# A change to a kernel

A Trainium2 kernel in raw Bass. Each change is traced through the code before it is run; then its result is given, and at the end why.

## The inputs

From the reference program:

~~~python
D_MODEL = 1024
BATCH = 1
SEQ = 1024
DEPTH = 1
D_MIX = D_MODEL
HY_WIDTH = D_MIX // 4
LRU_WIDTH = D_MIX // 4
MLA_HEADS = 8
MLA_V_DIM = (D_MIX - HY_WIDTH - LRU_WIDTH) // MLA_HEADS
MLA_NOPE_DIM = MLA_V_DIM
MLA_ROPE_DIM = MLA_V_DIM // 2
MLA_KV_LORA = 4 * MLA_V_DIM
MLA_Q_LORA = 12 * MLA_V_DIM
ROPE_THETA = 10000.0
Q_BLOCK = 128
HY_ORDER = 2
HY_SHORT_CONV = 3
HY_POS_EMB = 33
HY_FILTER_FFN = 64
HY_FAST_DECAY = 0.3
HY_SLOW_DECAY = 1.5
HY_DECAY_TARGET = 1e-2
LRU_BLOCKS = 4
LRU_BLOCK_WIDTH = LRU_WIDTH // LRU_BLOCKS
LRU_CONV = 4
LRU_C = 8.0
N_EXPERTS = 16
EC_CAPACITY_FACTOR = 2
EXPERT_FF = D_MODEL
EPS = 1e-5
IN_SIZES = [(HY_ORDER + 1) * HY_WIDTH, LRU_WIDTH, LRU_WIDTH, MLA_Q_LORA, MLA_KV_LORA, MLA_ROPE_DIM]
N_IN = sum(IN_SIZES)
IN_SPLITS = [int(v) for v in np.cumsum(IN_SIZES)[:-1]]
kernel_name = "hybrid_hyena_rglru_mla_ecmoe_encoder"
F32 = jnp.float32
~~~

The reference program's inputs, by name, type and shape:

~~~text
x: float32 [1, 1024, 1024]
ln_in_g: float32 [1024]
ln_in_b: float32 [1024]
w_in: float32 [1, 1024, 2336]
hy_conv_w: float32 [1, 3, 768]
hy_conv_b: float32 [1, 768]
hy_ffn_w1: float32 [1, 33, 64]
hy_ffn_b1: float32 [1, 64]
hy_sin_f1: float32 [1, 64]
hy_ffn_w2: float32 [1, 64, 64]
hy_ffn_b2: float32 [1, 64]
hy_sin_f2: float32 [1, 64]
hy_ffn_w3: float32 [1, 64, 1024]
hy_skip: float32 [1, 2, 256]
lru_conv_w: float32 [1, 4, 256]
lru_conv_b: float32 [1, 256]
lru_wa: float32 [1, 2, 4, 64, 64]
lru_ba: float32 [1, 2, 256]
lru_wx: float32 [1, 2, 4, 64, 64]
lru_bx: float32 [1, 2, 256]
lru_lambda: float32 [1, 2, 256]
mla_q_norm_g: float32 [1, 768]
mla_w_uq: float32 [1, 768, 768]
mla_kv_norm_g: float32 [1, 256]
mla_w_ukv: float32 [1, 256, 1024]
group_norm_g: float32 [1, 1024]
w_out: float32 [1, 1024, 1024]
ln_mix_g: float32 [1, 1024]
ln_mix_b: float32 [1, 1024]
router_w: float32 [1, 1024, 16]
exp_w_gate: float32 [1, 16, 1024, 1024]
exp_w_up: float32 [1, 16, 1024, 1024]
exp_w_down: float32 [1, 16, 1024, 1024]
ln_ffn_g: float32 [1, 1024]
ln_ffn_b: float32 [1, 1024]
~~~

## The kernel

This version passes the check below. Parts that the changes do not touch are left out, as marked.

~~~python
import numpy as np
import concourse.bass as bass
from concourse import mybir
from contextlib import ExitStack
F32 = mybir.dt.float32
F32R = mybir.dt.float32r
U32 = mybir.dt.uint32
ALU = mybir.AluOpType
ACT = mybir.ActivationFunctionType
AX = mybir.AxisListType
P = 128
D = 1024
T = 1024
KT = D // P
TT = T // P
HALF = 512
HYW = D // 4
LRW = D // 4
NH, DV, DR = 8, 64, 32
DQ = DV + DR
QL, KVL = 12 * DV, 4 * DV
FFN, POS = 64, 33
NE, CAP = 16, 2 * T // 16
NE2 = 32 + NE
NIN = 3 * HYW + 2 * LRW + QL + KVL + DR
EPS = 1e-5
ALPHA = 2.0 ** 0.25
SCALE = float(DQ) ** -0.5
LRU_C = 8.0
MAGIC = 1.5 * 2.0 ** 23
TWO_PI_HI = 6.28125
TWO_PI_LO = 2.0 * np.pi - 6.28125
PI_IN = 3.1415925
C_HYW, C_HYB, C_LRW, C_LRB = 0, 18, 24, 32
C_BA, C_BX, C_LAM, C_QG, C_KVG = 34, 38, 42, 46, 52
C_GN, C_LG, C_LB, N_PAR = 54, 62, 70, 78
def shape_constants():
    f32 = np.float32
    tab = np.zeros((P, 352), f32)
    tab[:, 0:128] = np.eye(P)
    tab[:, 128:256] = 1.0
    for i in range(DR // 2):
        tab[DV + DR // 2 + i, 256 + DV + i] = 1.0
        tab[DV + i, 256 + DV + DR // 2 + i] = 1.0
    order = np.concatenate([np.arange(0, T, 2), np.arange(1, T, 2)])
    t = np.linspace(0.0, 1.0, T, dtype=f32)[:, None]
    bands = (POS - 1) // 2
    freqs = np.linspace(1e-4, bands - 1, bands, dtype=f32)[None, :]
    ang = (f32(2.0 * np.pi) * np.arange(T, dtype=f32)[:, None] * freqs / f32(T)).astype(f32)
    a64 = ang.astype(np.float64)
    z = np.concatenate([t, np.cos(a64), -np.sin(a64)], axis=-1).astype(f32)
    lo, hi = np.log(1e-2) / 1.5, np.log(1e-2) / 0.3
    deltas = np.abs(np.linspace(lo, hi, HYW, dtype=f32))
    window = np.exp((-t * deltas[None, :]).astype(np.float64)).astype(f32)
    j = np.arange(HALF)
    w = np.pi * (2 * j + 1) / (2.0 * T)
    fall = np.concatenate([w, np.pi - w])
    n = order[:, None]
    tau = (np.arange(HALF) + 0.5)[:, None]
    inv = 1.0 / T
    rope = 10000.0 ** (-np.arange(0, DR, 2, dtype=f32) / f32(DR))
    rang = (np.arange(T, dtype=f32)[:, None] * rope.astype(f32)[None, :]).astype(np.float64).T
    out = {
        "c_tab": tab, "c_pos": z[order].T, "c_win": window[order],
        "c_fc": np.cos(n * w), "c_fs": np.sin(n * w),
        "c_dc": np.cos(tau * fall), "c_ds": np.sin(tau * fall),
        "c_ic": (np.cos(tau * fall) * inv).T, "c_is": (np.sin(tau * fall) * inv).T,
        "c_cos": np.concatenate([np.cos(rang), np.cos(rang)]),
        "c_sin": np.concatenate([-np.sin(rang), np.sin(rang)]),
    }
    return {k: np.ascontiguousarray(v, dtype=f32) for k, v in out.items()}
def encoder(nc, A, out):
    ctx = ExitStack()
    with ctx:
        def sem(name):
            return ctx.enter_context(nc.semaphore(name))
        WORDS, ARENA_AT = 53200, 16512
        arena = nc.alloc_sbuf_tensor_at("arena", [P, WORDS], F32, offset=ARENA_AT)
        psum = ctx.enter_context(nc.psum_tensor("psum", [P, 8 * HALF], F32))
        def mem(at, *dims, p0=0, p1=P):
            n = int(np.prod(dims))
            assert at + n <= WORDS
            return shaped(arena[p0:p1, at:at + n], dims)
# ... lines 84 to 91 left out
        def parts(at, *dims, p1=P):
            n = int(np.prod(dims))
            both = nc.alloc_sbuf_tensor_at(f"split_at_{at}_{dims[-1]}", [P, 2 * n], F32R, offset=ARENA_AT + 4 * at)
            return shaped(both[0:p1, 0:n], dims), shaped(both[0:p1, n:2 * n], dims), shaped(both[0:p1, 0:n].bitcast(F32), dims)
        def bank(b, n=1, p0=0, p1=P):
            return psum[p0:p1, HALF * b:HALF * (b + n)]
        def dram(name, shape):
            return nc.dram_tensor(name, shape, F32, kind="Internal").ap()
        xhat_dram = dram("xhat_scratch", [T, D])
        x1_dram = dram("x1_scratch", [T, D])
        acc_dram = dram("acc_scratch", [T, D])
        ident, ones, rot = mem(0, 128), mem(128, 128), mem(256, 96, p1=DQ)
        par = mem(352, 80)
        w1, w2 = mem(432, FFN, p1=POS), mem(496, FFN, p1=FFN)
        fpar = mem(560, 4, p1=FFN)
# ... lines 107 to 151 left out
        rb, rb_lru = mem(5072, T), mem(8144, T)
        cos_t, sin_t = mem(6096, T), mem(7120, T)
        hs = mem(17360, 2, T)
        la, lx, lt = mem(19408, 2, T), mem(21456, 2, T), mem(23504, 2, T)
        ld = mem(25552, T)
        lruw = mem(52176, 8, 128)
        wuq = mem(26576, 6, NH * DQ)
        wukv = mem(31184, 2, 1024)
        cq, ckv = mem(39888, 6, T), mem(46032, 2, T)
        kr = mem(48080, T, p1=DQ)
        sq = mem(49104, T)
        yT_hy = mem(50128, 2, T)
        yT_lru = hs
        v_at, o_at = mem(9168, TT, NH * DV), mem(13264, TT, NH * DV)
        qh, kh = mem(33744, 2, T), mem(35792, 2, T)
        rtmp, rtmp2 = mem(37840, T), mem(25552, T)
        p_at, pT = mem(19408, 2, T), mem(21456, 2, T)
        yT_at = mem(23504, 4, T)
        wout = mem(976, KT, D)
        gin, bin_ = mem(9168, D), mem(10192, D)
# ... lines 172 to 177 left out
        WC, WS = 12, 3
# ... lines 179 to 186 left out
        s_par, s_wint, s_fmat = sem("params_ld"), sem("window_ld"), sem("filter_mats_ld")
# ... lines 188 to 194 left out
        s_pj, s_pja, s_pjv = sem("proj_psum"), sem("proj_read_act"), sem("proj_read_dve")
# ... lines 196 to 200 left out
        s_zero, s_lw, s_spa, s_spv = sem("zeroed"), sem("lru_w_ld"), sem("softplus_exp"), sem("softplus_done")
        s_gmm, s_gact, s_lact, s_lv, s_hsg = sem("gates_psum"), sem("gates_read"), sem("lru_act"), sem("lru_dve"), sem("lru_gated")
        s_sq, s_ssq, s_rsd, s_rb = sem("squares"), sem("squares_summed"), sem("rms_root"), sem("rms_applied")
        s_mw, s_rope, s_krm, s_kro = sem("mla_w_ld"), sem("rope_ld"), sem("kr_partner_psum"), sem("kr_roped")
        s_vmm, s_va, s_vv = sem("v_psum"), sem("v_copied_act"), sem("v_copied_dve")
        s_hp, s_hpa, s_hpv = sem("head_proj_psum"), sem("head_proj_act"), sem("head_proj_dve")
        s_qk, s_nm, s_exp, s_tr = sem("scores_psum"), sem("neg_max"), sem("exp_done"), sem("probs_turned")
        s_pta, s_ptv, s_pv, s_ov = sem("probsT_act"), sem("probsT_dve"), sem("pv_psum"), sem("o_done")
        s_osd, s_on, s_oT, s_oc = sem("o_root"), sem("o_normed"), sem("o_turned"), sem("yT_at_done")
# ... lines 210 to 226 left out
        def links(eng, chain):
            count = [0]
            def link(ins):
                count[0] += 1
                ins.then_inc(chain, 1)
                eng.wait_ge(chain, count[0])
            return link
        def tokens(ap):
            return ap.rearrange("(t p) d -> p t d", p=P)
        def rows(ap):
            return ap.rearrange("(k p) n -> p k n", p=P)
        def flat(ap3):
            return ap3.rearrange("p a b -> p (a b)")
        def reverse(m, a, b):
            return u_hy[:, m, T - 1 - a:T - 1 - b:-1]
# ... lines 242 to 245 left out
        PROJ = ([(P * m, P) for m in range(10)] + [(KV0 + P * m, P) for m in range(2)] + [(KR0, DR)]
                + [(CQ0 + P * m, P) for m in range(6)])
        N_HY, I_LR, I_LG, I_KV, I_KR, I_CQ = 6, 6, 8, 10, 12, 13
        CHUNKS = [(256 * c, 256) for c in range(5)] + [(KV0, 256), (KR0, DR)] + [(CQ0 + 256 * c, 256) for c in range(3)]
        LAST = [1, 3, 5, 7, 9, 11, 12, 14, 16, 18]
        def chunk_of(i):
            return min(c for c in range(len(CHUNKS)) if LAST[c] >= i)
        def proj_bank(i):
            return 2 * (i % 2) if i < N_HY else 6 if i < I_LG else 4 + 2 * (i % 2)
        def proj_before(i):
            return max([j for j in range(i) if proj_bank(j) == proj_bank(i)], default=None)
        def dve_reads(i):
            return sum(j not in (I_LG, I_LG + 1, I_KR) for j in range(i + 1))
        def act_read(i):
            if i in (I_KV, I_KV + 1):
                return s_sq, i - I_KV + 1
            return (s_sq, i - I_CQ + 3) if i >= I_CQ else (s_pja, min(i, I_KV) + 1)
        block = ctx.enter_context(nc.Block())
        @block.sync
        def _(sp):
            sp.dma_start(mem(0, 352), A["c_tab"]).then_inc(s_par, 16)
            for at, src in ((C_HYW, A["hy_conv_w"][0].rearrange("k (m p) -> (k m) p", p=P)),
                            (C_HYB, A["hy_conv_b"][0].rearrange("(m p) -> m p", p=P)),
                            (C_LRW, A["lru_conv_w"][0].rearrange("k (m p) -> (k m) p", p=P)),
# ... lines 270 to 298 left out
            def load_w(c):
                c0, w = CHUNKS[c]
                if c >= 3:
                    sp.wait_ge(s_pj, LAST[c - 3] + 1)
                sp.dma_start(win_w[:, c % 3, :, 0:w], w_in[:, :, c0:c0 + w]).then_inc(s_w[c % 3], 16)
# ... lines 304 to 306 left out
            for dst, name in ((dc, "c_dc"), (ds_, "c_ds"), (ic, "c_ic"), (is_, "c_is")):
                sp.dma_start(dst, rows(A[name])).then_inc(s_dmat, 16)
            sp.wait_ge(s_sin, 4)
            sp.dma_start(skipb, A["hy_skip"][0].partition_broadcast(P)).then_inc(s_dmat, 16)
            load_w(3)
            load_w(4)
            sp.wait_ge(s_inv, 8)
            sp.dma_start(wuq, rows(A["mla_w_uq"][0])).then_inc(s_mw, 16)
            sp.dma_start(wukv, rows(A["mla_w_ukv"][0])).then_inc(s_mw, 16)
            sp.wait_ge(s_z, 8)
            sp.dma_start(cos_t[DV:DQ, :], A["c_cos"]).then_inc(s_rope, 16)
            sp.dma_start(sin_t[DV:DQ, :], A["c_sin"]).then_inc(s_rope, 16)
            load_w(5)
            sp.wait_ge(s_zero, 1)
            for d in range(2):
                for g, name in enumerate(("lru_wa", "lru_wx")):
# ... lines 323 to 325 left out
                                         A[name][0, d, 2 * c + b]).then_inc(s_lw, 16)
            for c in range(6, len(CHUNKS)):
                load_w(c)
            sp.wait_ge(s_hpv, 2 * NH)
            sp.wait_ge(s_hpa, 4 * NH)
            sp.dma_start(wout, rows(A["w_out"][0])).then_inc(s_wo, 16)
            sp.wait_ge(s_pv, NH * TT)
            for dst, src in ((gin, A["ln_in_g"]), (bin_, A["ln_in_b"]), (gmix, A["ln_mix_g"][0]), (bmix, A["ln_mix_b"][0])):
                sp.dma_start(dst, src.partition_broadcast(P)).then_inc(s_gb, 16)
            for i in range(2):
                sp.dma_start(xres[:, i, :], xh_tok[:, i, :]).then_inc(s_xh[i], 16)
# ... lines 337 to 372 left out
        def _(pool):
            link = links(pool, s_pool)
            pool.memset(eps, EPS).then_inc(s_eps, 1)
            for nt in range(8):
                pool.wait_ge(s_hw, nt + 1)
                fwd, bwd = hw[:, nt % 2, 0:HALF], hw[:, nt % 2, HALF:]
                if nt == 0:
                    link(pool.memset(bwd[0:1, :], 0.0))
                pool.tensor_tensor(hf[:, nt, 0, :], fwd, bwd, ALU.add)
                pool.tensor_tensor(hf[:, nt, 1, :], fwd, bwd, ALU.subtract).then_inc(s_hab, 1)
            pool.wait_ge(s_z, 8)
            pool.memset(lruw, 0.0).then_inc(s_zero, 1)
            pool.memset(kr[0:DV, :], 0.0).then_inc(s_zero, 1)
            pool.wait_ge(s_gb, 64)
            for i in range(TT):
                res = xres[:, i % 2, :]
                pool.wait_ge(s_xh[i % 2], 16 * (i // 2 + 1))
                link(pool.tensor_tensor(res, res, gin, ALU.mult))
                pool.tensor_tensor(res, res, bin_, ALU.add).then_inc(s_res, 1)
            def gather(e, slot):
                copied, col = 2 * e + 2, slice(e, e + 1) if isinstance(e, int) else bass.ds(e, 1)
                pool.tensor_copy(idx_e[:, slot:slot + 1], idx_t[:, col]).then_inc(s_ie, 1)
                pool.tensor_copy(gate_e[:, slot:slot + 1], gate_t[:, col]).then_inc(s_ie, 1)
                pool.wait_ge(s_ie, copied)
                if not isinstance(e, int):
                    pool.tensor_tensor(idle[:, 0:1], eps, eps, ALU.add)
                pool.indirect_dma_start(xe[:, slot, :], None, x1_dram,
                                        bass.IndirectOffsetOnAxis(ap=idx_e[:, slot:slot + 1], axis=0)).then_inc(s_xe[slot], 16)
            def scatter(e, slot):
                pool.wait_ge(s_yea, e + 1)
                pool.wait_ge(s_yev, e + 1)
                if not isinstance(e, int):
                    pool.tensor_tensor(idle[:, 1:2], eps, eps, ALU.add)
                pool.indirect_dma_start(acc_dram, bass.IndirectOffsetOnAxis(ap=idx_e[:, slot:slot + 1], axis=0),
                                        ye[:, slot, :], None, compute_op=ALU.add).then_inc(s_sc, 16)
            for i in range(2):
                pool.wait_ge(s_x1st[i], 16 * TT // 2)
                pool.wait_ge(s_acst[i], 16 * TT // 2)
            pool.wait_ge(s_idxc, 1)
            gather(0, 0)
            gather(1, 1)
            scatter(0, 0)
            pool.wait_ge(s_sc, 16)
            gather(2, 0)
            scatter(1, 1)
            with pool.Fori(2, NE - 2, 2) as e:
                for n, slot in ((e, 0), (e + 1, 1)):
                    pool.wait_ge(s_sc, 16 * n)
                    pool.wait_ge(s_xep, 2 * n + 2)
                    gather(n + 1, 1 - slot)
                    scatter(n, slot)
            pool.wait_ge(s_sc, 16 * (NE - 2))
            gather(NE - 1, 1)
            scatter(NE - 2, 0)
            pool.wait_ge(s_sc, 16 * (NE - 1))
            scatter(NE - 1, 1)
        @block.scalar
        def _(act):
# ... lines 431 to 437 left out
            def in_root(i):
                act.wait_ge(s_st, i + 1)
                a(sd[:, i % 2:i % 2 + 1], mv[:, i % 2, 1:2], ACT.Sqrt, bias=eps).then_inc(s_sd, 1)
# ... lines 441 to 504 left out
            def gates(q):
                la_, lx_, lt_ = la[:, q % 2, :], lx[:, q % 2, :], lt[:, q % 2, :]
                if q == 0:
                    act.wait_ge(s_spv, 1)
                if q >= 2:
                    act.wait_ge(s_lv, 2 * (q - 1))
                for j in range(2):
                    act.wait_ge(s_gmm, 2 * q + j + 1)
                    h = slice(HALF * j, HALF * j + HALF)
                    a(lx_[:, h], bank(1), ACT.Sigmoid, bias=par[:, C_BX + q:C_BX + q + 1])
                    a(lt_[:, h], bank(0), ACT.Sigmoid, bias=par[:, C_BA + q:C_BA + q + 1]).then_inc(s_gact, 1)
                act.wait_ge(s_gact, 2 * q + 2)
                a(la_, lt_, ACT.Exp, scale=nsp8[:, q:q + 1])
                a(lt_, lt_, ACT.Tanh, scale=sp8[:, q:q + 1]).then_inc(s_lact, 1)
                act.wait_ge(s_lv, 2 * q + 1)
                a(lt_, lt_, ACT.Sqrt, scale=2.0).then_inc(s_lact, 1)
            def squares(i, n):
                act.wait_ge(s_pj, i + 1)
                if n:
                    act.wait_ge(s_ssq, n)
                a(sq, bank(proj_bank(i), 2), ACT.Square).then_inc(s_sq, 1)
            def rms_root(dst, n, k):
                act.wait_ge(s_ssq, n)
                a(dst, bank(2, 2), ACT.Sqrt, scale=1.0 / k, bias=eps).then_inc(s_rsd, 1)
# ... lines 529 to 540 left out
            for c in range(2, 6):
                squares(I_CQ + c, 2 + c)
            act.wait_ge(s_rb, 1)
            rms_root(rb, 8, QL)
            for c in range(2):
                act.wait_ge(s_hsg, c + 1)
                act.wait_ge(s_ssq, 8 + c)
                a(sq, hs[:, c, :], ACT.Square).then_inc(s_sq, 1)
            rms_root(rb_lru, 10, LRW)
            for t in range(0, TT, 2):
                act.wait_ge(s_vmm, t + 1)
                a(v_at[:, t, :], bank(0), ACT.Copy).then_inc(s_va, 1)
            def head_copy(h, s):
                act.wait_ge(s_hp, 6 * h + s + 1)
                if h >= 2 and s == 0:
                    act.wait_ge(s_qk, TT * (h - 1))
                dst, p1 = (qh, DQ) if s < 2 else (kh, DV)
                a(dst[0:p1, h % 2, HALF * (s % 2):HALF * (s % 2) + HALF], bank(6, p1=p1), ACT.Copy).then_inc(s_hpa, 1)
            def probs_copy(n):
                act.wait_ge(s_tr, 2 * n + 1)
                if n >= 2:
                    act.wait_ge(s_pv, n - 1)
                a(pT[:, n % 2, 0:HALF], bank(4), ACT.Copy).then_inc(s_pta, 1)
            for s in (0, 1, 4, 5):
                head_copy(0, s)
            for n in range(NH * TT):
                h, qt = divmod(n, TT)
                act.wait_ge(s_nm, n + 1)
# ... lines 569 to 571 left out
                  accum_out=rsum[:, n % 4:n % 4 + 1]).then_inc(s_exp, 1)
                if n >= 1:
                    probs_copy(n - 1)
                if h + 1 < NH and qt in (1, 2, 5, 6):
                    head_copy(h + 1, qt - 1)
            probs_copy(NH * TT - 1)
            for t in range(TT):
                act.wait_ge(s_ov, NH * TT - TT + t + 1)
                link(a(sq[:, 0:HALF], o_at[:, t, :], ACT.Square, accum_out=ass[:, t:t + 1]))
                a(asd[:, t:t + 1], ass[:, t:t + 1], ACT.Sqrt, scale=1.0 / (NH * DV), bias=eps).then_inc(s_osd, 1)
            def router_exp(i):
                act.wait_ge(s_rm, i + 1)
# ... lines 584 to 608 left out
            def turned(dst, b, bank_, event, n, done):
                act.wait_ge(event, n)
                a(flat(dst[0])[:, HALF * b:HALF * b + HALF], bank(bank_), ACT.Copy).then_inc(done, 1)
# ... lines 612 to 646 left out
        def _(pe):
# ... lines 648 to 685 left out
            def project(i):
                c = chunk_of(i)
                c0, w = PROJ[i]
                at = c0 - CHUNKS[c][0]
                p0 = DV if i == I_KR else 0
                pe.wait_ge(s_w[c % 3], 16 * (c // 3 + 1))
                before = proj_before(i)
                if before is not None:
                    pe.wait_ge(*act_read(before))
                    pe.wait_ge(s_pjv, dve_reads(before))
                for k in range(KT):
                    for j in range(2):
                        ins = mm(bank(proj_bank(i) + j, 1, p0, p0 + w), win_w[:, c % 3, k, at:at + w], xT[:, k, HALF * j:HALF * j + HALF],
                                 start=(k == 0), stop=(k == KT - 1))
                ins.then_inc(s_pj, 1)
# ... lines 701 to 755 left out
            def gates(q):
                d, c = divmod(q, 2)
                if q == 0:
                    pe.wait_ge(s_lw, 16 * 16)
                    pe.wait_ge(s_hyc, 2)
                    pe.wait_ge(s_pjv, dve_reads(I_LR + 1))
                for j in range(2):
                    if 2 * q + j:
                        pe.wait_ge(s_gact, 2 * q + j)
                    for g in range(2):
                        ins = mm(bank(g), lruw[:, 4 * d + 2 * g + c, :], xr[:, c, HALF * j:HALF * j + HALF], start=True, stop=True)
                    ins.then_inc(s_gmm, 1)
            def sum_squares(n, first, last):
                if n == 2 or n == 8:
                    pe.wait_ge(s_rsd, 1 if n == 2 else 2)
                pe.wait_ge(s_sq, n + 1)
                for j in range(2):
                    ins = mm(bank(2 + j), ones, sq[:, HALF * j:HALF * j + HALF], start=first, stop=last)
                ins.then_inc(s_ssq, 1)
# ... lines 775 to 779 left out
            sum_squares(1, False, True)
            project(I_KR)
            gates(2)
            pe.wait_ge(*act_read(I_KR))
            pe.wait_ge(s_gact, 6)
            for j in range(2):
                ins = mm(bank(j, p1=DQ), rot, kr[:, HALF * j:HALF * j + HALF], start=True, stop=True)
            ins.then_inc(s_krm, 1)
            project(I_CQ)
            project(I_CQ + 1)
            sum_squares(2, True, False)
            pe.wait_ge(s_kro, 1)
            gates(3)
            for c in range(2, 6):
                project(I_CQ + c)
                sum_squares(1 + c, False, False)
            sum_squares(7, False, True)
            sum_squares(8, True, False)
            sum_squares(9, False, True)
            pe.wait_ge(s_mw, 32)
            pe.wait_ge(s_rb, 1)
            pe.wait_ge(s_gact, 8)
            wv = wukv.rearrange("p k (h n) -> p k h n", h=NH)
            for t in range(TT):
                if t >= 2:
                    pe.wait_ge((s_va, s_vv)[t % 2], t // 2)
                for k in range(2):
                    ins = mm(bank(t % 2), ckv[:, k, P * t:P * t + P], wv[:, k, :, DV:], start=(k == 0), stop=(k == 1))
                ins.then_inc(s_vmm, 1)
            def head_step(h, s):
                if s == 0:
                    if h:
                        pe.wait_ge(s_hpa, 4 * h)
                    else:
                        pe.wait_ge(s_rb, 2)
                        pe.wait_ge(*act_read(len(PROJ) - 1))
                elif s in (1, 2):
                    pe.wait_ge(s_hpa, 4 * h + s)
                elif s in (3, 4):
                    pe.wait_ge(s_hpv, 2 * h + s - 2)
                else:
                    pe.wait_ge(s_hpa, 4 * h + 3)
                h0 = HALF * (s % 2)
                if s < 2:
                    for k in range(6):
                        ins = mm(bank(6, p1=DQ), wuq[:, k, DQ * h:DQ * h + DQ], cq[:, k, h0:h0 + HALF], start=(k == 0), stop=(k == 5))
                elif s < 4:
                    ins = mm(bank(6, p1=DQ), rot, qh[0:DQ, h % 2, h0:h0 + HALF], start=True, stop=True)
                else:
                    for k in range(2):
                        ins = mm(bank(6, p1=DV), wv[:, k, h, 0:DV], ckv[:, k, h0:h0 + HALF], start=(k == 0), stop=(k == 1))
                ins.then_inc(s_hp, 1)
            def scores(n):
                h, qt = divmod(n, TT)
                if qt == 0:
                    pe.wait_ge(s_hpa, 4 * h + 4)
                    pe.wait_ge(s_hpv, 2 * h + 2)
                if n == 0:
                    pe.wait_ge(s_kro, 2)
                    pe.wait_ge(s_rsd, 3)
                    pe.wait_ge(s_va, TT // 2)
                    pe.wait_ge(s_vv, TT // 2)
                if n >= 2:
                    pe.wait_ge(s_exp, n - 1)
                for j in range(2):
                    ins = mm(bank(2 * (n % 2) + j), qh[0:DQ, h % 2, P * qt:P * qt + P], kh[0:DQ, h % 2, HALF * j:HALF * j + HALF], start=True, stop=True)
                ins.then_inc(s_qk, 1)
            def probs_turn(n):
                pe.wait_ge(s_exp, n + 1)
                for b in range(2):
                    if n:
                        pe.wait_ge((s_pta, s_ptv)[b], n)
                    for k in range(4):
                        ins = pe.transpose(bank(4 + b)[:, P * k:P * k + P], p_at[:, n % 2, HALF * b + P * k:HALF * b + P * k + P], ident)
                    ins.then_inc(s_tr, 1)
            def pv(n):
                h = n // TT
                pe.wait_ge(s_pta, n + 1)
                pe.wait_ge(s_ptv, n + 1)
                if n:
                    pe.wait_ge(s_ov, n)
                for k in range(KT):
                    ins = mm(bank(7)[:, DV * (n % 2):DV * (n % 2) + DV], pT[:, n % 2, P * k:P * k + P], v_at[:, k, DV * h:DV * h + DV],
                             start=(k == 0), stop=(k == KT - 1))
                ins.then_inc(s_pv, 1)
            for s in range(6):
                head_step(0, s)
            scores(0)
            N = NH * TT
            for n in range(N):
# ... lines 870 to 872 left out
                probs_turn(n)
                if n:
                    pv(n - 1)
                if h + 1 < NH and qt < 6:
                    head_step(h + 1, qt)
            pv(N - 1)
            for t in range(TT):
                pe.wait_ge(s_on, t + 1)
# ... lines 881 to 985 left out
        def _(v):
# ... lines 987 to 1006 left out
            def norm_rows(x, root, inv, mv_):
                link(v.reciprocal(inv, root))
                return ts(x, x, mv_[:, 0:1], inv, ALU.subtract, ALU.mult)
# ... lines 1010 to 1027 left out
            def by_order(ap):
                return ap.rearrange("p (o c) -> p o c", o=2)
# ... lines 1030 to 1039 left out
            def hy_copy(m):
                v.wait_ge(s_ut, 2 * m + 2)
                v.tensor_copy(g_hy[:, m // 2, :, 1, P * (m % 2):P * (m % 2) + P], bank(5).rearrange("p (i c) -> p i c", i=4)).then_inc(s_utv, 1)
# ... lines 1043 to 1122 left out
            def scan(q):
                d, c = divmod(q, 2)
                la_, lx_, lt_ = la[:, q % 2, :], lx[:, q % 2, :], lt[:, q % 2, :]
                v.wait_ge(s_lact, 2 * q + 1)
                link(ts(ld, lt_, 1.0, None, ALU.add))
                link(v.reciprocal(ld, ld))
                tt(lt_, lt_, ld, ALU.mult).then_inc(s_lv, 1)
                link(tt(lx_, lx_, xr[:, c, :], ALU.mult))
                v.wait_ge(s_lact, 2 * q + 2)
                link(tt(lx_, lx_, lt_, ALU.mult))
                if d == 0:
                    v.tensor_tensor_scan(hs[:, c, :], la_, lx_, 0.0, ALU.mult, ALU.add).then_inc(s_lv, 1)
                else:
                    link(v.tensor_tensor_scan(ld[:, ::-1], la_[:, ::-1], lx_[:, ::-1], 0.0, ALU.mult, ALU.add))
                    v.wait_ge(s_lv, 2 * c + 2)
                    tt(hs[:, c, :], hs[:, c, :], ld, ALU.add).then_inc(s_lv, 1)
                    v.wait_ge(s_lv, 2 * q + 2)
                    tt(hs[:, c, :], hs[:, c, :], gelu[:, c, :], ALU.mult).then_inc(s_hsg, 1)
# ... lines 1141 to 1146 left out
            scan(1)
            v.wait_ge(s_rsd, 1)
            link(v.reciprocal(rb, rb))
            for c in range(2):
                ins = tt(ckv[:, c, :], ckv[:, c, :], rb, ALU.mult)
            ins.then_inc(s_rb, 1)
            v.wait_ge(s_rope, 32)
            v.wait_ge(s_krm, 1)
            tt(rtmp2[DV:DQ, :], bank(0, 2, DV, DQ), sin_t[DV:DQ, :], ALU.mult)
            link(tt(kr[DV:DQ, :], kr[DV:DQ, :], cos_t[DV:DQ, :], ALU.mult))
            tt(kr[DV:DQ, :], kr[DV:DQ, :], rtmp2[DV:DQ, :], ALU.add).then_inc(s_kro, 1)
            v.wait_ge(s_kro, 1)
            scan(2)
            for c in range(6):
                latent(I_CQ + c, cq[:, c, :], par[:, C_QG + c:C_QG + c + 1])
                if c == 1:
                    scan(3)
            v.wait_ge(s_rsd, 2)
            link(v.reciprocal(rb, rb))
            for c in range(6):
                ins = tt(cq[:, c, :], cq[:, c, :], rb, ALU.mult)
            ins.then_inc(s_rb, 1)
            v.wait_ge(s_rsd, 3)
            link(v.reciprocal(rb_lru, rb_lru))
            for c in range(2):
                ins = stt(yT_lru[:, c, :], hs[:, c, :], par[:, C_GN + 2 + c:C_GN + 3 + c], rb_lru, ALU.mult, ALU.mult)
            ins.then_inc(s_rb, 1)
            v.wait_ge(s_pj, len(PROJ))
            v.wait_ge(s_kro, 1)
            for b in range(2):
                ins = v.tensor_copy(kh[DV:DQ, b, :], kr[DV:DQ, :])
            ins.then_inc(s_kro, 1)
            for t in range(1, TT, 2):
                v.wait_ge(s_vmm, t + 1)
                v.tensor_copy(v_at[:, t, :], bank(1)).then_inc(s_vv, 1)
            def rope(h, s):
                hh = slice(HALF * s, HALF * s + HALF)
                q, tmp = qh[DV:DQ, h % 2, hh], rtmp[DV:DQ, hh]
                v.wait_ge(s_hp, 6 * h + 3 + s)
                tt(tmp, bank(6, 1, DV, DQ), sin_t[DV:DQ, hh], ALU.mult)
                link(tt(q, q, cos_t[DV:DQ, hh], ALU.mult))
                tt(q, q, tmp, ALU.add).then_inc(s_hpv, 1)
            def row_max(n):
                v.wait_ge(s_qk, n + 1)
                link(v.tensor_reduce(mx[:, n % 2:n % 2 + 1], bank(2 * (n % 2), 2), AX.X, ALU.max))
                ts(nm[:, n % 2:n % 2 + 1], mx[:, n % 2:n % 2 + 1], -SCALE, None, ALU.mult).then_inc(s_nm, 1)
            def probs_copy(n):
                v.wait_ge(s_tr, 2 * n + 2)
                if n >= 2:
                    v.wait_ge(s_pv, n - 1)
                v.tensor_copy(pT[:, n % 2, HALF:], bank(5)).then_inc(s_ptv, 1)
            def output(n):
                h, qt = divmod(n, TT)
                v.wait_ge(s_pv, n + 1)
                link(v.reciprocal(rinv[:, n % 2:n % 2 + 1], rsum[:, n % 4:n % 4 + 1]))
                ts(o_at[:, qt, DV * h:DV * h + DV], bank(7)[:, DV * (n % 2):DV * (n % 2) + DV], rinv[:, n % 2:n % 2 + 1], None, ALU.mult).then_inc(s_ov, 1)
            rope(0, 0)
            rope(0, 1)
            N = NH * TT
            for n in range(N):
                h, qt = divmod(n, TT)
                row_max(n)
                if n >= 1:
                    probs_copy(n - 1)
                if n >= 2:
                    output(n - 2)
                if h + 1 < NH and qt in (3, 4):
                    rope(h + 1, qt - 3)
            probs_copy(N - 1)
            output(N - 2)
            output(N - 1)
# ... lines 1218 to 1333 left out
_INS = ["x", "ln_in_g", "ln_in_b", "w_in", "hy_conv_w", "hy_conv_b", "hy_ffn_w1", "hy_ffn_b1", "hy_sin_f1",
# ... lines 1335 to 1337 left out
def kernel(**inputs):
# ... lines 1339 to 1346 left out
    aps = {name: nc.dram_tensor(f"in_{name}", a.shape, _mybir.dt.from_np(a.dtype), kind="ExternalInput").ap()
           for name, a in given.items()}
    out = nc.dram_tensor("out_0", (1, T, D), F32, kind="ExternalOutput").ap()
# ... lines 1350 to 1353 left out
~~~

## The check

Each version is built for the chip and then run in the instruction-level simulator with its race detector on. The run must end, and the outputs must be finite and agree with the reference within bounds. A version can fail by a data race, a semaphore race, a deadlock, NaN or inf, wrong values, a read of memory that it has not written, or a refusal by the build. The simulator fills memory that was never written with NaN and refuses most reads of bytes that still belong to an earlier tile.

## Change 1, to the kernel above

~~~diff
--- before.py
+++ after.py
@@ -36,12 +36,9 @@
 C_GN, C_LG, C_LB, N_PAR = 54, 62, 70, 78
 def shape_constants():
     f32 = np.float32
-    tab = np.zeros((P, 352), f32)
-    tab[:, 0:128] = np.eye(P)
-    tab[:, 128:256] = 1.0
-    for i in range(DR // 2):
-        tab[DV + DR // 2 + i, 256 + DV + i] = 1.0
-        tab[DV + i, 256 + DV + DR // 2 + i] = 1.0
+    tab = np.concatenate([np.eye(P), np.ones((P, P))], axis=1)
+    partner = np.arange(P) // DR * DR + (np.arange(P) + DR // 2) % DR
+    rot = np.eye(P)[partner]
     order = np.concatenate([np.arange(0, T, 2), np.arange(1, T, 2)])
     t = np.linspace(0.0, 1.0, T, dtype=f32)[:, None]
     bands = (POS - 1) // 2
@@ -65,8 +62,9 @@
         "c_fc": np.cos(n * w), "c_fs": np.sin(n * w),
         "c_dc": np.cos(tau * fall), "c_ds": np.sin(tau * fall),
         "c_ic": (np.cos(tau * fall) * inv).T, "c_is": (np.sin(tau * fall) * inv).T,
-        "c_cos": np.concatenate([np.cos(rang), np.cos(rang)]),
-        "c_sin": np.concatenate([-np.sin(rang), np.sin(rang)]),
+        "c_rot": rot,
+        "c_cos": np.concatenate([np.cos(rang), np.cos(rang)] * (P // DR)),
+        "c_sin": np.concatenate([-np.sin(rang), np.sin(rang)] * (P // DR)),
     }
     return {k: np.ascontiguousarray(v, dtype=f32) for k, v in out.items()}
 def encoder(nc, A, out):
@@ -100,7 +98,7 @@
         xhat_dram = dram("xhat_scratch", [T, D])
         x1_dram = dram("x1_scratch", [T, D])
         acc_dram = dram("acc_scratch", [T, D])
-        ident, ones, rot = mem(0, 128), mem(128, 128), mem(256, 96, p1=DQ)
+        ident, ones = mem(0, 128), mem(128, 128)
         par = mem(352, 80)
         w1, w2 = mem(432, FFN, p1=POS), mem(496, FFN, p1=FFN)
         fpar = mem(560, 4, p1=FFN)
@@ -155,17 +153,22 @@
         la, lx, lt = mem(19408, 2, T), mem(21456, 2, T), mem(23504, 2, T)
         ld = mem(25552, T)
         lruw = mem(52176, 8, 128)
-        wuq = mem(26576, 6, NH * DQ)
-        wukv = mem(31184, 2, 1024)
+        wq = mem(26576, 6, NH * DV)
+        wqr = mem(29648, 6, NH * DR)
+        wk, wv = mem(31184, 2, NH * DV), mem(32208, 2, NH * DV)
         cq, ckv = mem(39888, 6, T), mem(46032, 2, T)
-        kr = mem(48080, T, p1=DQ)
+        kr = mem(48080, T)
         sq = mem(49104, T)
         yT_hy = mem(50128, 2, T)
         yT_lru = hs
-        v_at, o_at = mem(9168, TT, NH * DV), mem(13264, TT, NH * DV)
-        qh, kh = mem(33744, 2, T), mem(35792, 2, T)
-        rtmp, rtmp2 = mem(37840, T), mem(25552, T)
-        p_at, pT = mem(19408, 2, T), mem(21456, 2, T)
+        v_at, o_at = mem(9168, TT, NH * DV), mem(27600, TT, NH * DV)
+        rot = mem(784, 128)
+        qrope, rtmp, rtmp_k = mem(25552, T), mem(52176, T), mem(25552, T)
+        q_at = [mem(13264, NH // 2, T, p1=DQ), mem(976, NH // 2, T, p1=DQ)]
+        k_at = [mem(19408, NH // 2, T, p1=DV), mem(33744, NH // 2, T, p1=DV)]
+        qs = [parts(23504, T, p1=DQ), parts(39888, T, p1=DQ)]
+        ks = [parts(37840, T, p1=DQ), parts(41936, T, p1=DQ)]
+        pT, p_at = mem(43984, 2, T), mem(46032, 2, T)
         yT_at = mem(23504, 4, T)
         wout = mem(976, KT, D)
         gin, bin_ = mem(9168, D), mem(10192, D)
@@ -203,7 +206,8 @@
         s_sq, s_ssq, s_rsd, s_rb = sem("squares"), sem("squares_summed"), sem("rms_root"), sem("rms_applied")
         s_mw, s_rope, s_krm, s_kro = sem("mla_w_ld"), sem("rope_ld"), sem("kr_partner_psum"), sem("kr_roped")
         s_vmm, s_va, s_vv = sem("v_psum"), sem("v_copied_act"), sem("v_copied_dve")
-        s_hp, s_hpa, s_hpv = sem("head_proj_psum"), sem("head_proj_act"), sem("head_proj_dve")
+        s_hp, s_hpa, s_hpv = sem("heads_psum"), sem("heads_copied_act"), sem("heads_copied_dve")
+        s_qro, s_qkh, s_qkl = sem("queries_roped"), sem("head_high"), sem("head_split")
         s_qk, s_nm, s_exp, s_tr = sem("scores_psum"), sem("neg_max"), sem("exp_done"), sem("probs_turned")
         s_pta, s_ptv, s_pv, s_ov = sem("probsT_act"), sem("probsT_dve"), sem("pv_psum"), sem("o_done")
         s_osd, s_on, s_oT, s_oc = sem("o_root"), sem("o_normed"), sem("o_turned"), sem("yT_at_done")
@@ -260,10 +264,16 @@
             if i in (I_KV, I_KV + 1):
                 return s_sq, i - I_KV + 1
             return (s_sq, i - I_CQ + 3) if i >= I_CQ else (s_pja, min(i, I_KV) + 1)
+        HEADS = [("key", i) for i in range(4)] + [("rope", 0), ("query", 0), ("rope", 1), ("query", 1), ("query", 2), ("query", 3)]
+        U_HEAD0 = HEADS.index(("query", 0))
+        def heads_bank(u):
+            return 4 + 2 * (u % 2)
+        def dve_heads(u):
+            return sum(kind != "rope" for kind, _ in HEADS[:u + 1])
         block = ctx.enter_context(nc.Block())
         @block.sync
         def _(sp):
-            sp.dma_start(mem(0, 352), A["c_tab"]).then_inc(s_par, 16)
+            sp.dma_start(mem(0, 256), A["c_tab"]).then_inc(s_par, 16)
             for at, src in ((C_HYW, A["hy_conv_w"][0].rearrange("k (m p) -> (k m) p", p=P)),
                             (C_HYB, A["hy_conv_b"][0].rearrange("(m p) -> m p", p=P)),
                             (C_LRW, A["lru_conv_w"][0].rearrange("k (m p) -> (k m) p", p=P)),
@@ -311,11 +321,14 @@
             load_w(3)
             load_w(4)
             sp.wait_ge(s_inv, 8)
-            sp.dma_start(wuq, rows(A["mla_w_uq"][0])).then_inc(s_mw, 16)
-            sp.dma_start(wukv, rows(A["mla_w_ukv"][0])).then_inc(s_mw, 16)
+            for dst, name, n_k, d0 in ((wq, "mla_w_uq", 6, 0), (wqr, "mla_w_uq", 6, DV), (wk, "mla_w_ukv", 2, 0), (wv, "mla_w_ukv", 2, DV)):
+                w = dst.shape[2] // NH
+                for k in range(n_k):
+                    src = A[name][0, P * k:P * k + P, :].rearrange("p (h n) -> p h n", h=NH)[:, :, d0:d0 + w]
+                    sp.dma_start(dst[:, k, :].rearrange("p (h n) -> p h n", h=NH), src).then_inc(s_mw, 16)
             sp.wait_ge(s_z, 8)
-            sp.dma_start(cos_t[DV:DQ, :], A["c_cos"]).then_inc(s_rope, 16)
-            sp.dma_start(sin_t[DV:DQ, :], A["c_sin"]).then_inc(s_rope, 16)
+            for dst, name in ((rot, "c_rot"), (cos_t, "c_cos"), (sin_t, "c_sin")):
+                sp.dma_start(dst, A[name]).then_inc(s_rope, 16)
             load_w(5)
             sp.wait_ge(s_zero, 1)
             for d in range(2):
@@ -326,8 +339,7 @@
                                          A[name][0, d, 2 * c + b]).then_inc(s_lw, 16)
             for c in range(6, len(CHUNKS)):
                 load_w(c)
-            sp.wait_ge(s_hpv, 2 * NH)
-            sp.wait_ge(s_hpa, 4 * NH)
+            sp.wait_ge(s_qkl, 2 * NH + 2)
             sp.dma_start(wout, rows(A["w_out"][0])).then_inc(s_wo, 16)
             sp.wait_ge(s_pv, NH * TT)
             for dst, src in ((gin, A["ln_in_g"]), (bin_, A["ln_in_b"]), (gmix, A["ln_mix_g"][0]), (bmix, A["ln_mix_b"][0])):
@@ -382,7 +394,7 @@
                 pool.tensor_tensor(hf[:, nt, 1, :], fwd, bwd, ALU.subtract).then_inc(s_hab, 1)
             pool.wait_ge(s_z, 8)
             pool.memset(lruw, 0.0).then_inc(s_zero, 1)
-            pool.memset(kr[0:DV, :], 0.0).then_inc(s_zero, 1)
+            pool.memset(kr, 0.0).then_inc(s_zero, 1)
             pool.wait_ge(s_gb, 64)
             for i in range(TT):
                 res = xres[:, i % 2, :]
@@ -542,27 +554,48 @@
                 squares(I_CQ + c, 2 + c)
             act.wait_ge(s_rb, 1)
             rms_root(rb, 8, QL)
+            for t in range(0, TT, 2):
+                act.wait_ge(s_vmm, t + 1)
+                a(v_at[:, t, :], bank(0), ACT.Copy).then_inc(s_va, 1)
             for c in range(2):
                 act.wait_ge(s_hsg, c + 1)
                 act.wait_ge(s_ssq, 8 + c)
                 a(sq, hs[:, c, :], ACT.Square).then_inc(s_sq, 1)
             rms_root(rb_lru, 10, LRW)
-            for t in range(0, TT, 2):
-                act.wait_ge(s_vmm, t + 1)
-                a(v_at[:, t, :], bank(0), ACT.Copy).then_inc(s_va, 1)
-            def head_copy(h, s):
-                act.wait_ge(s_hp, 6 * h + s + 1)
-                if h >= 2 and s == 0:
+            def heads_copy(u):
+                act.wait_ge(s_hp, u + 1)
+                kind, i = HEADS[u]
+                if kind == "rope":
+                    if i:
+                        act.wait_ge(s_qro, 1)
+                    dst, src = qrope, bank(heads_bank(u), 2)
+                else:
+                    at = (k_at if kind == "key" else q_at)[i // 2]
+                    dst, src = at[0:DV, 2 * i % 4, :], bank(heads_bank(u), 2, 0, DV)
+                a(dst, src, ACT.Copy).then_inc(s_hpa, 1)
+            def head_high(h, part):
+                if h >= 2:
                     act.wait_ge(s_qk, TT * (h - 1))
-                dst, p1 = (qh, DQ) if s < 2 else (kh, DV)
-                a(dst[0:p1, h % 2, HALF * (s % 2):HALF * (s % 2) + HALF], bank(6, p1=p1), ACT.Copy).then_inc(s_hpa, 1)
+                if part == 0:
+                    a(qs[h % 2][0][0:DQ, :], q_at[h // 4][:, h % 4, :], ACT.Copy).then_inc(s_qkh, 1)
+                else:
+                    a(ks[h % 2][0][0:DV, :], k_at[h // 4][:, h % 4, :], ACT.Copy).then_inc(s_qkh, 1)
+            def rotary_high(slot):
+                a(ks[slot][0][DV:DQ, :], kr[DV:DQ, :], ACT.Copy).then_inc(s_qkh, 1)
             def probs_copy(n):
                 act.wait_ge(s_tr, 2 * n + 1)
                 if n >= 2:
                     act.wait_ge(s_pv, n - 1)
                 a(pT[:, n % 2, 0:HALF], bank(4), ACT.Copy).then_inc(s_pta, 1)
-            for s in (0, 1, 4, 5):
-                head_copy(0, s)
+            for u in range(len(HEADS)):
+                heads_copy(u)
+                if u == U_HEAD0:
+                    act.wait_ge(s_hpv, dve_heads(U_HEAD0))
+                    act.wait_ge(s_pj, len(PROJ))
+                    act.wait_ge(s_qro, 1)
+                    for step in (lambda: head_high(0, 0), lambda: head_high(0, 1), lambda: rotary_high(0)):
+                        step()
+            act.wait_ge(s_hp, len(HEADS))
             for n in range(NH * TT):
                 h, qt = divmod(n, TT)
                 act.wait_ge(s_nm, n + 1)
@@ -572,8 +605,10 @@
                   accum_out=rsum[:, n % 4:n % 4 + 1]).then_inc(s_exp, 1)
                 if n >= 1:
                     probs_copy(n - 1)
-                if h + 1 < NH and qt in (1, 2, 5, 6):
-                    head_copy(h + 1, qt - 1)
+                if n == 0:
+                    rotary_high(1)
+                if h + 1 < NH and qt in (1, 3):
+                    head_high(h + 1, qt // 2)
             probs_copy(NH * TT - 1)
             for t in range(TT):
                 act.wait_ge(s_ov, NH * TT - TT + t + 1)
@@ -780,10 +815,11 @@
             sum_squares(1, False, True)
             project(I_KR)
             gates(2)
+            pe.wait_ge(s_rope, 48)
             pe.wait_ge(*act_read(I_KR))
             pe.wait_ge(s_gact, 6)
             for j in range(2):
-                ins = mm(bank(j, p1=DQ), rot, kr[:, HALF * j:HALF * j + HALF], start=True, stop=True)
+                ins = mm(bank(j), rot, kr[:, HALF * j:HALF * j + HALF], start=True, stop=True)
             ins.then_inc(s_krm, 1)
             project(I_CQ)
             project(I_CQ + 1)
@@ -794,58 +830,63 @@
                 project(I_CQ + c)
                 sum_squares(1 + c, False, False)
             sum_squares(7, False, True)
-            sum_squares(8, True, False)
-            sum_squares(9, False, True)
-            pe.wait_ge(s_mw, 32)
+            pe.wait_ge(s_mw, 16 * 16)
             pe.wait_ge(s_rb, 1)
             pe.wait_ge(s_gact, 8)
-            wv = wukv.rearrange("p k (h n) -> p k h n", h=NH)
             for t in range(TT):
                 if t >= 2:
                     pe.wait_ge((s_va, s_vv)[t % 2], t // 2)
                 for k in range(2):
-                    ins = mm(bank(t % 2), ckv[:, k, P * t:P * t + P], wv[:, k, :, DV:], start=(k == 0), stop=(k == 1))
+                    ins = mm(bank(t % 2), ckv[:, k, P * t:P * t + P], wv[:, k, :], start=(k == 0), stop=(k == 1))
                 ins.then_inc(s_vmm, 1)
-            def head_step(h, s):
-                if s == 0:
-                    if h:
-                        pe.wait_ge(s_hpa, 4 * h)
+            sum_squares(8, True, False)
+            sum_squares(9, False, True)
+            for u, (kind, i) in enumerate(HEADS):
+                if u == 0:
+                    pe.wait_ge(*act_read(len(PROJ) - 1))
+                    pe.wait_ge(s_pjv, dve_reads(len(PROJ) - 1))
+                if u >= 2:
+                    pe.wait_ge(s_hpa, u - 1)
+                    pe.wait_ge(s_hpv, dve_heads(u - 2))
+                if kind == "rope" and i == 0:
+                    pe.wait_ge(s_rb, 2)
+                w, src, n_k = {"key": (wk, ckv, 2), "query": (wq, cq, 6), "rope": (wqr, cq, 6)}[kind]
+                for k in range(n_k):
+                    for j in range(2):
+                        ins = mm(bank(heads_bank(u) + j), w[:, k, P * i:P * i + P], src[:, k, HALF * j:HALF * j + HALF], start=(k == 0), stop=(k == n_k - 1))
+                ins.then_inc(s_hp, 1)
+                if u and HEADS[u - 1][0] == "rope":
+                    r = HEADS[u - 1][1]
+                    pe.wait_ge(s_hpa, u)
+                    if r:
+                        pe.wait_ge(s_qro, r)
                     else:
-                        pe.wait_ge(s_rb, 2)
-                        pe.wait_ge(*act_read(len(PROJ) - 1))
-                elif s in (1, 2):
-                    pe.wait_ge(s_hpa, 4 * h + s)
-                elif s in (3, 4):
-                    pe.wait_ge(s_hpv, 2 * h + s - 2)
-                else:
-                    pe.wait_ge(s_hpa, 4 * h + 3)
-                h0 = HALF * (s % 2)
-                if s < 2:
-                    for k in range(6):
-                        ins = mm(bank(6, p1=DQ), wuq[:, k, DQ * h:DQ * h + DQ], cq[:, k, h0:h0 + HALF], start=(k == 0), stop=(k == 5))
-                elif s < 4:
-                    ins = mm(bank(6, p1=DQ), rot, qh[0:DQ, h % 2, h0:h0 + HALF], start=True, stop=True)
-                else:
-                    for k in range(2):
-                        ins = mm(bank(6, p1=DV), wv[:, k, h, 0:DV], ckv[:, k, h0:h0 + HALF], start=(k == 0), stop=(k == 1))
-                ins.then_inc(s_hp, 1)
+                        pe.wait_ge(s_rsd, 3)
+                    for j in range(2):
+                        ins = mm(bank(2 + j), rot, qrope[:, HALF * j:HALF * j + HALF], start=True, stop=True)
+                    ins.then_inc(s_krm, 1)
             def scores(n):
                 h, qt = divmod(n, TT)
-                if qt == 0:
-                    pe.wait_ge(s_hpa, 4 * h + 4)
-                    pe.wait_ge(s_hpv, 2 * h + 2)
                 if n == 0:
-                    pe.wait_ge(s_kro, 2)
-                    pe.wait_ge(s_rsd, 3)
+                    pe.wait_ge(s_qro, 2)
                     pe.wait_ge(s_va, TT // 2)
                     pe.wait_ge(s_vv, TT // 2)
+                if qt == 0:
+                    pe.wait_ge(s_qkl, 3 if h == 0 else 2 * h + 4)
                 if n >= 2:
                     pe.wait_ge(s_exp, n - 1)
+                q, k = qs[h % 2], ks[h % 2]
                 for j in range(2):
-                    ins = mm(bank(2 * (n % 2) + j), qh[0:DQ, h % 2, P * qt:P * qt + P], kh[0:DQ, h % 2, HALF * j:HALF * j + HALF], start=True, stop=True)
+                    out_, qc, kc = bank(2 * (n % 2) + j), slice(P * qt, P * qt + P), slice(HALF * j, HALF * j + HALF)
+                    mm(out_, q[0][0:DQ, qc], k[0][0:DQ, kc], start=True, stop=False)
+                    mm(out_, q[0][0:DQ, qc], k[1][0:DQ, kc], start=False, stop=False)
+                    ins = mm(out_, q[1][0:DQ, qc], k[0][0:DQ, kc], start=False, stop=True)
                 ins.then_inc(s_qk, 1)
             def probs_turn(n):
                 pe.wait_ge(s_exp, n + 1)
+                if n == 0:
+                    pe.wait_ge(s_hpa, len(HEADS))
+                    pe.wait_ge(s_hpv, dve_heads(len(HEADS) - 1))
                 for b in range(2):
                     if n:
                         pe.wait_ge((s_pta, s_ptv)[b], n)
@@ -862,8 +903,6 @@
                     ins = mm(bank(7)[:, DV * (n % 2):DV * (n % 2) + DV], pT[:, n % 2, P * k:P * k + P], v_at[:, k, DV * h:DV * h + DV],
                              start=(k == 0), stop=(k == KT - 1))
                 ins.then_inc(s_pv, 1)
-            for s in range(6):
-                head_step(0, s)
             scores(0)
             N = NH * TT
             for n in range(N):
@@ -873,8 +912,6 @@
                 probs_turn(n)
                 if n:
                     pv(n - 1)
-                if h + 1 < NH and qt < 6:
-                    head_step(h + 1, qt)
             pv(N - 1)
             for t in range(TT):
                 pe.wait_ge(s_on, t + 1)
@@ -1150,11 +1187,11 @@
             for c in range(2):
                 ins = tt(ckv[:, c, :], ckv[:, c, :], rb, ALU.mult)
             ins.then_inc(s_rb, 1)
-            v.wait_ge(s_rope, 32)
+            v.wait_ge(s_rope, 48)
             v.wait_ge(s_krm, 1)
-            tt(rtmp2[DV:DQ, :], bank(0, 2, DV, DQ), sin_t[DV:DQ, :], ALU.mult)
+            tt(rtmp_k[DV:DQ, :], bank(0, 2, DV, DQ), sin_t[DV:DQ, :], ALU.mult)
             link(tt(kr[DV:DQ, :], kr[DV:DQ, :], cos_t[DV:DQ, :], ALU.mult))
-            tt(kr[DV:DQ, :], kr[DV:DQ, :], rtmp2[DV:DQ, :], ALU.add).then_inc(s_kro, 1)
+            tt(kr[DV:DQ, :], kr[DV:DQ, :], rtmp_k[DV:DQ, :], ALU.add).then_inc(s_kro, 1)
             v.wait_ge(s_kro, 1)
             scan(2)
             for c in range(6):
@@ -1163,29 +1200,55 @@
                     scan(3)
             v.wait_ge(s_rsd, 2)
             link(v.reciprocal(rb, rb))
+            def value_copy(t):
+                v.wait_ge(s_vmm, t + 1)
+                v.tensor_copy(v_at[:, t, :], bank(1)).then_inc(s_vv, 1)
             for c in range(6):
+                if c % 2 == 0:
+                    value_copy(c + 1)
                 ins = tt(cq[:, c, :], cq[:, c, :], rb, ALU.mult)
             ins.then_inc(s_rb, 1)
-            v.wait_ge(s_rsd, 3)
-            link(v.reciprocal(rb_lru, rb_lru))
-            for c in range(2):
-                ins = stt(yT_lru[:, c, :], hs[:, c, :], par[:, C_GN + 2 + c:C_GN + 3 + c], rb_lru, ALU.mult, ALU.mult)
-            ins.then_inc(s_rb, 1)
-            v.wait_ge(s_pj, len(PROJ))
-            v.wait_ge(s_kro, 1)
-            for b in range(2):
-                ins = v.tensor_copy(kh[DV:DQ, b, :], kr[DV:DQ, :])
-            ins.then_inc(s_kro, 1)
-            for t in range(1, TT, 2):
-                v.wait_ge(s_vmm, t + 1)
-                v.tensor_copy(v_at[:, t, :], bank(1)).then_inc(s_vv, 1)
-            def rope(h, s):
-                hh = slice(HALF * s, HALF * s + HALF)
-                q, tmp = qh[DV:DQ, h % 2, hh], rtmp[DV:DQ, hh]
-                v.wait_ge(s_hp, 6 * h + 3 + s)
-                tt(tmp, bank(6, 1, DV, DQ), sin_t[DV:DQ, hh], ALU.mult)
-                link(tt(q, q, cos_t[DV:DQ, hh], ALU.mult))
-                tt(q, q, tmp, ALU.add).then_inc(s_hpv, 1)
+            value_copy(TT - 1)
+            def heads_copy(u):
+                kind, i = HEADS[u]
+                at = (k_at if kind == "key" else q_at)[i // 2]
+                v.wait_ge(s_hp, u + 1)
+                v.tensor_copy(at[0:DV, (2 * i + 1) % 4, :], bank(heads_bank(u), 2, DV, P)).then_inc(s_hpv, 1)
+            def rope(i):
+                v.wait_ge(s_krm, 2 + i)
+                tt(rtmp, bank(2, 2), sin_t, ALU.mult)
+                link(tt(qrope, qrope, cos_t, ALU.mult))
+                for h in range(4):
+                    rows_ = slice(DR * h, DR * h + DR)
+                    ins = tt(q_at[i][DV:DQ, h, :], qrope[rows_, :], rtmp[rows_, :], ALU.add)
+                ins.then_inc(s_qro, 1)
+            def head_low(h, part):
+                v.wait_ge(s_qkh, (1 if h == 0 else 2 * h + 3) + part)
+                if part == 0:
+                    _, lo, hi = qs[h % 2]
+                    tt(lo[0:DQ, :], q_at[h // 4][:, h % 4, :], hi[0:DQ, :], ALU.subtract).then_inc(s_qkl, 1)
+                else:
+                    _, lo, hi = ks[h % 2]
+                    tt(lo[0:DV, :], k_at[h // 4][:, h % 4, :], hi[0:DV, :], ALU.subtract).then_inc(s_qkl, 1)
+            def rotary_low(slot):
+                v.wait_ge(s_qkh, 3 + slot)
+                _, lo, hi = ks[slot]
+                tt(lo[DV:DQ, :], kr[DV:DQ, :], hi[DV:DQ, :], ALU.subtract).then_inc(s_qkl, 1)
+            for u, (kind, i) in enumerate(HEADS):
+                if kind != "rope":
+                    heads_copy(u)
+                if u and HEADS[u - 1][0] == "rope":
+                    rope(HEADS[u - 1][1])
+                if u == 1:
+                    v.wait_ge(s_rsd, 3)
+                    link(v.reciprocal(rb_lru, rb_lru))
+                    for c in range(2):
+                        ins = stt(yT_lru[:, c, :], hs[:, c, :], par[:, C_GN + 2 + c:C_GN + 3 + c], rb_lru, ALU.mult, ALU.mult)
+                    ins.then_inc(s_rb, 1)
+                if u == U_HEAD0 + 1:
+                    head_low(0, 0)
+                    head_low(0, 1)
+                    rotary_low(0)
             def row_max(n):
                 v.wait_ge(s_qk, n + 1)
                 link(v.tensor_reduce(mx[:, n % 2:n % 2 + 1], bank(2 * (n % 2), 2), AX.X, ALU.max))
@@ -1200,8 +1263,6 @@
                 v.wait_ge(s_pv, n + 1)
                 link(v.reciprocal(rinv[:, n % 2:n % 2 + 1], rsum[:, n % 4:n % 4 + 1]))
                 ts(o_at[:, qt, DV * h:DV * h + DV], bank(7)[:, DV * (n % 2):DV * (n % 2) + DV], rinv[:, n % 2:n % 2 + 1], None, ALU.mult).then_inc(s_ov, 1)
-            rope(0, 0)
-            rope(0, 1)
             N = NH * TT
             for n in range(N):
                 h, qt = divmod(n, TT)
@@ -1210,8 +1271,10 @@
                     probs_copy(n - 1)
                 if n >= 2:
                     output(n - 2)
-                if h + 1 < NH and qt in (3, 4):
-                    rope(h + 1, qt - 3)
+                if n == 0:
+                    rotary_low(1)
+                if h + 1 < NH and qt in (2, 4):
+                    head_low(h + 1, qt // 2 - 1)
             probs_copy(N - 1)
             output(N - 2)
             output(N - 1)
~~~

### Trace

1. The hunks in order.
   - Constants: `c_tab` shrinks to 256 columns. A 128x128 `c_rot` is added, and cos/sin are tiled to 128 rows.
   - Layout: `rot` at 784; `wq/wqr/wk/wv`; `kr` on 128 partitions; `q_at`, `k_at`, `qs`, `ks`, `qrope`, `rtmp`; `o_at`, `p_at` and `pT` are moved.
   - Semaphores: `s_qro`, `s_qkh`, `s_qkl` are added. `HEADS` has ten units on banks 4-7.
   - Sync: 16 weight DMAs, 3 rope DMAs, and a new gate for `wout`.
   - Pool: the `kr` memset covers all partitions.
   - Scalar: value copies move earlier; `heads_copy`, `head_high`, `rotary_high` are new.
   - Tensor: value matmuls precede sums 8 and 9; the unit loop and three-matmul scores are new.
   - Vector: the matching copies, `rope(i)` and low halves.

2. Is `rot` still a correct partner swap? `partner` maps p to (p+16) mod 32 within its block, an involution, so `eye[partner]` is symmetric. Output row m is input row partner(m). For `kr`, rows 64..95 swap within themselves. Rows 96..127 are zeros from the wider memset, so K=128 reads no unwritten bytes. The sine rows are -sin on the first 16 and +sin on the next 16 of each block, as before.

3. Weight loads. `w = dst.shape[2] // NH` gives 64, 32, 64, 64. The offsets 0 and DV in rows of 96 and 128 per head pick nope, rope, key and value. The DMAs number 6+6+2+2=16, so `wait_ge(s_mw, 16 * 16)` is the full sum. The span 26576..33232 equals the old one. `s_rope` gets 48, waited by both PE and Vector.

4. Addresses in words.
   - `v_at` 9168..13264, `q_at[0]` ..17360, `hs` ..19408, `k_at[0]` ..23504, `qs[0]` ..25552, `qrope` ..26576.
   - `k_at[1]` 33744..37840, `ks[0]` ..39888, `qs[1]` ..41936, `ks[1]` ..43984, `pT` ..46032, `p_at` ..48080, `kr` ..49104.
   - `rtmp` 52176..53200 ends exactly at WORDS. `q_at[1]` is 976..5072. `o_at` 27600..31696 lies on weights.

5. Can the `kr` memset, now covering rows 64..95, hit the projected `kr`? The line that copies I_KR into `kr` is left out, as is any wait for `s_zero` 2. PE's printed waits directly before `rot` are `s_rope` 48, `act_read(I_KR)` and `s_gact` 6. The old PE read of rows 0..63 also needed `s_zero` 2 ordered somewhere unseen. If that wait precedes the projection or the copy, the wider memset is safe; if it stands only between copy and PE read, it is not. This remains a risk without a printed line deciding it.

6. Value move. PE finishes sum 7, waits `s_rb` 1 and `s_gact` 8, then fills banks 0/1. t=2 needs `s_va` 1 and t=3 needs `s_vv` 1. Vector's `value_copy(1)` follows `s_rsd` 2, which Scalar posts before its value copies. Scalar then squares `hs` (`s_hsg`, `s_ssq` 8, 9); PE's sums 8 and 9 come after the values. Vector interleaves copies 1, 3, 5 with `cq` scaling and does 7 last. No cycle; t=6 and 7 wait for 3 on each side.

7. Does anything overwrite scan data? Scalar's unit 0 writes `la[:,0]`; it has already passed `s_hsg` 2, posted at the end of scan(3). Vector's odd-head copies follow its own scans. `qrope` on `ld` and `qs[0]` on `lt` come later still. `rtmp` on `lruw` is written after `s_krm` 2, which PE posts after gates(3). `xr` and `gelu` addresses are left out, but their printed readers in scan(3) and gates(3) precede every `q_at` write.

8. Units. u=0: bank 4 waits the last projection's Scalar and Vector reads. u=2 waits `s_hpa` 1, `s_hpv` 1. u=4 (rope) waits 3 and 3, plus `s_rb` 2. u=5 puts query 0 in bank 6, then the rotation waits `s_hpa` 5 and `s_rsd` 3 and uses banks 2/3, already read by `rms_root`. u=6 waits 5 and dve_heads(4)=4. u=7 waits 6 and 5, then the second rotation waits `s_hpa` 7 and `s_qro` 1. u=9 waits 8 and 6.
   Scalar's wait before head 0 is `s_hpv` 5, and Vector has done four keys plus query 0 by then. Vector reaches `rope(0)` after copy 5; `s_krm` 2 needs only Scalar's copy 4. At u=6 it waits `s_qkh` 1, 2, 3, which Scalar posts after `s_qro` 1. The chain moves forward.

9. Do Scalar and Vector collide in a PSUM bank? Scalar reads partitions 0..63, Vector 64..127. The Trainium skill's PSUM page says different quadrants of one bank may be accessed at once. Rope units are copied by Scalar alone. No conflict.

10. `qrope` reuse: Scalar's second copy waits `s_qro` 1; that increment follows `s_krm` 2, so PE's read is finished too. In `rope`, the linked `qrope` product orders both products before the four adds, since Vector is strict FIFO and the link waits on the later one. Each add reads both inputs from quadrant h and writes partitions 64..95, so the different-quadrant input hang does not arise. The low-half subtractions also start both inputs together.

11. Split counts. `s_qkl`: 1, 2, 3 for head 0, 4 for the rotary slot 1, then 2h+3 and 2h+4; the total is 18, matching `2 * NH + 2`. `s_qkh` runs alike: `head_low(1,0)` waits 5. Slot 1's rotary rows are high at n=0 after exp(0) and low after row_max(0). scores(8) waits 6, reached at n=4. Middle case h=4: `head_high` waits `s_qk` 24, so head 2 has left slot 0. Last case h=7: scores wait 18. Rotary rows 64..95 survive because the head copies of `ks` touch only 0..63.

12. Score operands. `parts` gives high, low and a float32 view of the high part; `lo = q_at - hi` agrees with that. The three products hi·hi, hi·lo, lo·hi start and stop one group per bank, K=96, N=512. The helper `mm` is left out, but these tiles have the type `parts` already supplies.

13. Attention reuse. `p_at` over `ckv` is guarded by `act.wait_ge(s_hp, len(HEADS))`. `pT` over `cq` follows `s_tr`, hence all PE unit reads. scores(0) waits `s_qro` 2 and all value copies, freeing banks 0-3. `probs_turn(0)` waits all ten `s_hpa` and eight `s_hpv`, freeing 4-7. The `o_at` writes follow `s_pv`, after the weight reads. `wout` over `q_at[1]`, cos and sin waits `s_qkl` 18, after every read. The removed `s_kro` 2 had only the deleted `kh` copies behind it; `kr` reads inherit the first `s_kro` through `s_hpv` and `s_qro`.

14. Moved `o_at` against later loads: `gin` and `bin_` (9168..11216) follow `s_pv` 64 and miss 27600..31696. `yT_at` ends at 27600. The places of `gmix`, `bmix`, `xres`, and of whatever shares 784..912, are left out, so these overlaps cannot be formed.

15. Weighing. Printed counters, banks, quadrants and lifetimes all close. The riskiest access with a printed proof is Scalar overwriting `qrope`, closed by `act.wait_ge(s_qro, 1)`. Open risks are the widened `kr` memset and unseen addresses near 784 and 27600, where a fault would show as a race. The forecast is a pass.

Verdict before the run: it passes the check (chance of passing: 80 in 100).

### Result

The version failed with a data race.

~~~text
RaceCondition: Single-core race (core 0)
READ(arena_49) without proper synchronization with prior op WRITE(arena_49) which is Activation instruction #181, but this READ is only synchronized with Activation instructions through #180.
Prior Instruction I-840 : ACT Activation wait:S[heads_psum]>=6 out=[dt.float32@arena_49_set+13264:[[53200, 64], [1, 1024]]] in=[dt.float32@psum_set+3072:[[4096, 64], [1, 1024]], 0, 1, 0] func=ActivationFunctionType.Copy  update:S[heads_copied_act]++1
Current Instruction I-844 : ACT Activation wait:S[queries_roped]>=1 out=[dt.float32r@split_at_23504_1024_50_set:[[2048, 96], [1, 1024]]] in=[dt.float32@arena_49_set+13264:[[53200, 96], [1, 1024]], 0, 1, 0] func=ActivationFunctionType.Copy  update:S[head_high]++1
~~~

## Trying a fix

I-840 is Scalar's `heads_copy(5)`: it writes rows 0..63 of `q_at[0]`, slot 0, at word 13264 and makes `s_hpa` 6. I-844 is `head_high(0, 0)`, which reads rows 0..95 there. Scalar's waits between them are `s_hpv` 5, `s_pj` and `s_qro` 1. `s_qro` 1 follows `s_krm` 2, for which PE waits `s_hpa` 5 only, so it covers the rope copy of unit 4, likely #180, but not #181. Queue order does not order this read after the write. The new block at `u == U_HEAD0` omits that wait. A repair can supply `s_hpa` 6 before `head_high(0, 0)`; placed beside the other waits it also covers `head_high(0, 1)`, whose key rows come from unit 0. Later `head_high` reads of Scalar's copies wait `s_qk` 8 or more, behind PE's `s_hpa` 10 in `probs_turn(0)`.

~~~diff
--- before.py
+++ after.py
@@ -591,4 +591,5 @@
                 heads_copy(u)
                 if u == U_HEAD0:
+                    act.wait_ge(s_hpa, U_HEAD0 + 1)
                     act.wait_ge(s_hpv, dve_heads(U_HEAD0))
                     act.wait_ge(s_pj, len(PROJ))
~~~

Scalar alone raises `s_hpa`, and its sixth increment belongs to the very copy that `head_high(0, 0)` reads, so the wait closes the pair and needs no other engine to move: it adds no deadlock. Later increments come after the wait, so the count cannot race. The remaining printed reuses appear ordered. The risk is a second fault that this one hid, above all the unseen homes of `gmix`, `bmix` and `xres` against the moved tiles. A pass is likely. Chance of passing: 80 in 100.

The patched version passed the check.

The run confirms that one wait clears the race, and the check found no second fault behind it; the patched version was not run on a chip. The patch cures the fault: 6 is the own completion count of the copy that `head_high(0, 0)` reads. It gives up no part of the change, only the start of that read before the copy has completed. No further place to mend shows in the printed code.

## Why change 1 failed

The deciding rule is that program order on one engine other than PE does not cover a read-after-write: the read needs a wait or an explicit drain that proves the write's completion. It comes from the race detector, and the Trainium skill's Vector engine page agrees. It measured stale same-engine reads, including a ScalarE accumulator output used as the next `scale`.

Before the change Scalar never read back its head copies: PE read `qh` and `kh` behind its waits on `s_hpa`, and Vector's rope read `qh` behind `s_hp`.

Harm on a chip is unclear. The missing order is real, but the wait for `s_qro` 1 puts the rotation and `rope(0)` before the read, so the copy has likely landed. Not run.

The trace in hindsight. Step 8 went wrong. It wrote "Scalar's wait before head 0 is `s_hpv` 5, and Vector has done four keys plus query 0 by then" and closed with "The chain moves forward". That settles deadlock and Vector's odd head, but head 0 is the even head, written by Scalar itself. Program order was silently taken as completion.

The printed code showed the gap: `heads_copy` increments `s_hpa`, yet Scalar has no wait on it. Following `s_qro` 1 backwards gives only `s_hpa` 5, a number that step 8 itself recorded. `links`, which waits after each linked operation, marked the convention.

Step 15's "Printed counters, banks, quadrants and lifetimes all close" was therefore false. Its open risks, the wider `kr` memset and the unseen neighbours of 784 and 27600, stand unchanged in the patched version, so the check did not object to them.

To carry over. When a change makes an engine read a buffer that the same engine filled earlier, look for a wait on that write's own completion count. If the only waits go through other engines, trace each back to the highest count it proves and compare it with the write's number.
